# A change to a kernel

A Trainium2 kernel in raw Bass. Each change is traced through the code before it is run; then its result is given, and at the end why.

## The inputs

From the reference program:

~~~python
D_MODEL = 1024
BATCH = 1
SEQ = 512
DEPTH = 2
HEAD_DIM = 64
MLA_HEADS = 8
MLA_NOPE = 64
MLA_ROPE = 32
MLA_V = 64
MLA_Q_LORA = 384
MLA_KV_LORA = 256
ROPE_THETA = 10000.0
MOBA_HEADS = 8
MOBA_BLOCK = 256
MOBA_TOPK = 3
MOBA_QCHUNK = 32
SB_HEADS = 16
Q_BLOCK = 128
NUM_BUCKETS = 32
MAX_DISTANCE = 128
RMS_EPS = 1e-6
D_FF = -(-8 * D_MODEL // (3 * 256)) * 256
N_EVEN = (DEPTH + 1) // 2
N_ODD = DEPTH // 2
AB_IN = MLA_Q_LORA + MLA_KV_LORA + MLA_ROPE + 3 * MOBA_HEADS * HEAD_DIM
AB_OUT = MLA_HEADS * MLA_V + MOBA_HEADS * HEAD_DIM
SB_WIDTH = SB_HEADS * HEAD_DIM
kernel_name = 'hybrid_mla_moba_stickbreaking'
_drawn_inputs = setup_inputs
def setup_inputs(seed: int = 0) -> dict:
    key = jax.random.key(seed)
    ks = jax.random.split(key, 17)
    def nrm(k, shape, fan_in):
        return jax.random.normal(k, shape, jnp.float32) * (fan_in ** -0.5)
    def gain(k, shape):
        return 1.0 + 0.05 * jax.random.normal(k, shape, jnp.float32)
    return {
        'x': jax.random.normal(ks[0], (BATCH, SEQ, D_MODEL), jnp.float32),
        'mix_pre_g': gain(ks[1], (DEPTH, D_MODEL)),
        'mix_post_g': gain(ks[2], (DEPTH, D_MODEL)),
        'ffn_pre_g': gain(ks[3], (DEPTH, D_MODEL)),
        'ffn_post_g': gain(ks[4], (DEPTH, D_MODEL)),
        'ab_w_in': nrm(ks[5], (N_EVEN, D_MODEL, AB_IN), D_MODEL),
        'mla_q_norm_g': gain(ks[6], (N_EVEN, MLA_Q_LORA)),
        'mla_w_uq': nrm(ks[7], (N_EVEN, MLA_Q_LORA, MLA_HEADS * (MLA_NOPE + MLA_ROPE)), MLA_Q_LORA),
        'mla_kv_norm_g': gain(ks[8], (N_EVEN, MLA_KV_LORA)),
        'mla_w_ukv': nrm(ks[9], (N_EVEN, MLA_KV_LORA, MLA_HEADS * (MLA_NOPE + MLA_V)), MLA_KV_LORA),
        'ab_w_out': nrm(ks[10], (N_EVEN, AB_OUT, D_MODEL), AB_OUT),
        'rel_bias': 0.5 * jax.random.normal(ks[11], (NUM_BUCKETS, MOBA_HEADS), jnp.float32),
        'sb_w_qkv': nrm(ks[12], (N_ODD, D_MODEL, 3 * SB_WIDTH), D_MODEL),
        'sb_w_out': nrm(ks[13], (N_ODD, SB_WIDTH, D_MODEL), SB_WIDTH),
        'ffn_w_gate_up': nrm(ks[14], (DEPTH, D_MODEL, 2 * D_FF), D_MODEL),
        'ffn_w_down': nrm(ks[15], (DEPTH, D_FF, D_MODEL), D_FF),
    }
def setup_inputs(seed=0):
    import zlib
    import numpy as np
    out = dict(_drawn_inputs(seed))
    spreads = {}
    factors = {}
    for name, (base, spread) in spreads.items():
        noise = np.random.default_rng([zlib.crc32(name.encode()), seed]).standard_normal(out[name].shape)
        drawn = base * np.exp(spread * noise) if base else spread * noise
        out[name] = jnp.asarray(drawn.astype(out[name].dtype))
    for name, factor in factors.items():
        out[name] = (out[name] * factor).astype(out[name].dtype)
    return out
~~~

## The kernel

This version passes the check below. Parts that the changes do not touch are left out, as marked.

~~~python
import math
from contextlib import ExitStack
import numpy as np
import concourse.bass as bass
from concourse import mybir
F32 = mybir.dt.float32
F32R = mybir.dt.float32r
BF16 = mybir.dt.bfloat16
ALU = mybir.AluOpType
ACT = mybir.ActivationFunctionType
P = 128
T = 512
TT = T // P
D = 1024
KD = D // P
# ... lines 16 to 19 left out
HD = 64
ROPE = 32
QL, KVL = 384, 256
KQ, KKV = QL // P, KVL // P
MLA_QH = HD + ROPE
MLA_SCALE = float(MLA_QH) ** -0.5
SCALE = float(HD) ** -0.5
# ... lines 27 to 29 left out
MLA_PAIRS, MOBA_PAIRS, SB_PAIRS = 4, 4, 8
# ... lines 31 to 33 left out
COL_AT = {0: 0, 1: 512, 3: 896, 2: 1024}
CW = 1280
NSLOT = 3
# ... lines 37 to 43 left out
CH_SB = CH_DN0 + 3 * KD
CH_OUT1 = CH_SB + 3 * SB_PAIRS
# ... lines 46 to 53 left out
G_MIX_PRE, G_MIX_POST, G_FFN_PRE, G_FFN_POST, G_Q, G_KV, G_ROWS = 0, 16, 32, 48, 64, 67, 69
# ... lines 55 to 60 left out
def bucket_onehot():
    rel = 511 - np.arange(640)
    exact = NBUCKET // 2
    big = exact + (np.log(np.maximum(rel, exact).astype(np.float32) / np.float32(exact))
# ... lines 65 to 78 left out
def layer0_items():
    groups = []
# ... lines 81 to 90 left out
def bass_hybrid_two_layers(nc, x, mix_pre_g, mix_post_g, ffn_pre_g, ffn_post_g, ab_w_in,
# ... lines 92 to 95 left out
    bias_t = nc.dram_tensor("bias_by_distance", [8, P, 640], F32, kind="Internal")
    bias_row = nc.dram_tensor("bias_rows", [8, 640], F32, kind="Internal")
# ... lines 98 to 109 stand in the diff
        p, e = hh // 2, hh % 2
        if e:
            vt = groups[p + 1][-1] if p + 1 < len(groups) else None
            return [vt] + (groups[p + 2][0:2] if p + 2 < len(groups) else [None, None])
        if p + 1 >= len(groups):
            return [None] * 3
        g = groups[p + 1]
        return [g[2], None, g[3]] if len(g) == 5 else [g[2], None, None]
    ctx = ExitStack()
    with ctx:
        def sem(name):
# ... lines 121 to 153 stand in the diff
            oAh = sb(at0, "oA_hi", [P, 4, T], F32R)
            oAl = sb(at0, "oA_lo", [P, 4, T], F32R)
# ... lines 156 to 170 left out
            with ExitStack() as s:
                mq = [sb(s, f"mla_{n}", [P, 2, T], F32R) for n in ("q_hi", "q_lo")] \
# ... lines 173 to 180 left out
                r_kv = sb(s, "r_kv", [P, T])
# ... lines 182 to 193 left out
        with ExitStack() as s:
# ... lines 195 to 198 left out
            lsp = sb(s, "softplus", [P, 2, CW])
            nsh = sb(s, "nsp_hi", [P, 2, CW], F32R)
# ... lines 201 to 206 stand in the diff
            return ps[:, b, :]
        def banks(b):
            return ps[:, b:b + 3, :].rearrange("p b n -> p (b n)")
        SC, PT, O_BANK, P_BANK = banks(0), banks(3), 6, 7
# ... lines 211 to 213 left out
        raw_in = [sem(f"raw_in{n}") for n in range(NSLOT)]
# ... lines 215 to 217 left out
        w_hi, w_lo, w_used = sem("w_hi_done"), sem("w_lo_done"), sem("w_used")
# ... lines 219 to 239 left out
        pj_mm, pj_read, pj_hi, pj_lo = sem("proj_product"), sem("proj_bank_read"), sem("proj_hi"), sem("proj_lo")
        rp_odd = sem("rope_odd_rows")
        rp_sw, rp_cos, rp_sin, rp_done = sem("rope_swapped"), sem("rope_cos"), sem("rope_sin"), sem("rope_done")
        kr_hi, kr_lo = sem("k_rope_hi"), sem("k_rope_lo")
# ... lines 244 to 256 left out
        c_done, w_exp, sw_hi, sw_lo = sem("stick_sums"), sem("stick_exp"), sem("stick_hi"), sem("stick_lo")
        sv_done, so_hi_s, so_lo_s = sem("sb_pv_done"), sem("sb_o_hi"), sem("sb_o_lo")
        so_read = sem("sb_o_bank_read")
# ... lines 260 to 267 left out
        def load(sp, c, src, kt, cols, stride=None):
            if c.c0 >= NSLOT:
                sp.wait_ge(w_lo, c.n - NSLOT + 1)
# ... lines 271 to 284 left out
        def split_hi(act, c, also=None):
            if c.c0 >= CH_END:
                return
            if also:
                act.wait_ge(*also)
            act.wait_ge(raw_in[c.slot], 16 * (c.turn + 1))
            if c.c0 >= NSLOT:
                act.wait_ge(w_used, c.n - NSLOT + 1)
            w = width(c.c0)
            act.activation(wh[:, c.slot, 0:w], raw[:, c.slot, 0:w], ACT.Copy).then_inc(w_hi, 1)
        def split_lo(dve, c):
            if c.c0 >= CH_END:
                return
            dve.wait_ge(w_hi, c.n + 1)
            w = width(c.c0)
            dve.tensor_tensor(wl[:, c.slot, 0:w], raw[:, c.slot, 0:w], wh[:, c.slot, 0:w].bitcast(F32),
                              ALU.subtract).then_inc(w_lo, 1)
# ... lines 302 to 305 left out
        def project(pe, o, c, kt, stride, at, m, xh, xl, first=0, total=None, x_ready=None, inside=None,
                    inside_at=None):
            total = total or kt
            for k in range(kt):
# ... lines 310 to 312 left out
                last = mm3(o, wh[:, c.slot, s], wl[:, c.slot, s], xh[:, first + k, :], xl[:, first + k, :],
# ... lines 314 to 324 left out
        def stat_pe(pe, k, b, added, last=None, h=None):
# ... lines 326 to 349 left out
        def stat_dve(dve, k, b, dst, h=None):
            dve.wait_ge(st_rms, k + 1)
            nc.vector.reciprocal(rinv[:, span(h)], rms[:, span(h)]).then_inc(st_rinv, 1)
            dve.wait_ge(st_rinv, k + 1)
            if k:
                dve.wait_ge(st_bc, k)
            for t in tokens(h):
                last = nc.vector.tensor_scalar(diag[:, t, :], ident[:, :], rinv[:, t:t + 1], None, ALU.mult)
            last.then_inc(st_diag, 1)
            if dst is not None:
                stat_copy_dve(dve, k, b, dst)
        def stat_copy_dve(dve, k, b, dst):
            dve.wait_ge(st_bc, k + 1)
            nc.vector.tensor_copy(dst[:, :], bank(b)).then_inc(st_r, 1)
# ... lines 364 to 402 left out
        def f_pe(pe, chunks, fn, n, operands, f0, b):
# ... lines 404 to 407 left out
            for c, kt in chunks:
                pe.wait_ge(w_lo, c.n + 1)
                for k in range(kt):
                    s = slice(k * P, (k + 1) * P)
                    xh, xl = operands(pe, at)
                    last = mm3(bank(b), wh[:, c.slot, s], wl[:, c.slot, s], xh, xl,
# ... lines 414 to 426 left out
        def f_act_half(act, product, b, h, n, added, last=False):
# ... lines 428 to 447 left out
        OUT_BANKS = {CH_OUT0: (7, 0, 1, 2, 6), CH_OUT1: (7, 6, 0, 1, 2)}
# ... lines 449 to 451 left out
        def out_part(pe, ch, n, o_at, k0, k1):
            c = Chunk(ch + n)
            if k0 == 0:
                pe.wait_ge(w_lo, c.n + 1)
            for k in range(k0, k1):
                s = slice(k * P, (k + 1) * P)
                last = mm3(bank(OUT_BANKS[ch][n]), wh[:, c.slot, s], wl[:, c.slot, s], *o_at(k),
                           start=(k == 0), stop=(k == KD - 1))
            if k1 == KD:
                last.then_inc(w_used, 1)
# ... lines 462 to 736 left out
        def dn_sp(sp, ch, w):
            def tile(n0, i):
                for (c, kt), (k0, _) in zip(dn_chunks(ch, n0, i), DN_PARTS):
                    rows = w[k0 * P:(k0 + kt) * P, :]
# ... lines 741 to 902 left out
        ROPE_ROWS = slice(HD, HD + ROPE)
        ODD_ROPE = slice(HD - ROPE, HD)
        k_rope = logits[:, 1, 0:T]
        def rope_rows_dve(dve, x, number, scaled, rows=ROPE_ROWS):
            dve.wait_ge(*scaled)
            if number:
                dve.wait_ge(rp_done, number)
            nc.vector.stream_shuffle(rt[rows, 0, :], x[rows, :],
                                     [(j + ROPE // 2) % ROPE for j in range(ROPE)]).then_inc(rp_sw, 1)
        def rope_rows_pool(pool, x, number, scaled, rows=ROPE_ROWS):
            pool.wait_ge(*scaled)
            if number:
                pool.wait_ge(rp_done, number)
            nc.gpsimd.tensor_tensor(rt[rows, 1, :], x[rows, :], cs[rows, 0, :], ALU.mult).then_inc(rp_cos, 1)
            pool.wait_ge(rp_sw, number + 1)
            nc.gpsimd.tensor_tensor(rt[rows, 0, :], rt[rows, 0, :], cs[rows, 1, :], ALU.mult).then_inc(rp_sin, 1)
            pool.wait_ge(rp_cos, number + 1)
            pool.wait_ge(rp_sin, number + 1)
            if number == 0:
                x = k_rope
                nc.gpsimd.tensor_tensor(x[ODD_ROPE, :], rt[rows, 0, :], rt[rows, 1, :], ALU.add).then_inc(rp_odd, 1)
                pool.wait_ge(rp_odd, 1)
            nc.gpsimd.tensor_tensor(x[rows, :], rt[rows, 0, :], rt[rows, 1, :], ALU.add).then_inc(rp_done, 1)
        tiles = [tf[:, 0, :], tf[:, 1, :], diag[:, :, :].rearrange("p t n -> p (t n)")]
        def scaled_tile(it):
            return tiles[n_tf(it) % 3]
# ... lines 929 to 936 left out
        def head_of(it):
            return 2 * it[1] + it[2]
        def item_pe(pe, it):
            if it is None:
                return
            kind, p, e, c, first, last = it
            n = order[it[:3]]
            c = Chunk(c) if c is not None else None
            if n >= 7:
                pe.wait_ge(pj_read, n)
            elif n >= 5:
                pe.wait_ge(pj_read, n - 3)
            elif n == 4:
                pe.wait_ge(st_r, ST_R[N_CKV])
            if kind == "vt":
                pe.wait_ge(pj_read, n)
            if first:
                pe.wait_ge(w_lo, c.n + 1)
# ... lines 955 to 967 left out
            mm.then_inc(w_used if last else pj_mm, 1)
        split_at = {}
        for n, it in enumerate(items):
# ... lines 971 to 974 left out
        for it in items:
# ... lines 976 to 983 left out
        def qk_dst(it):
            kind, p, e = it[:3]
            if kind == "mq":
                rows = slice(0, P if e else MLA_QH)
# ... lines 988 to 994 left out
        def buffer_free(eng, it):
            kind, p, e = it[:3]
            if kind[0] == "m":
                h = head_of(it)
                if h >= 2 and kind in ("mq", "mk"):
                    eng.wait_ge(sc_done, 3 * (h - 1))
            elif kind in ("bq", "bk"):
# ... lines 1002 to 1007 stand in the diff
        def item_split_dve(dve, it):
            if it is not None and split_at[it[:3]] is not None:
                split_lo(dve, Chunk(split_at[it[:3]]))
        def item_act(act, it):
            if it is None:
                return
            kind, p, e, c, first, last = it
# ... lines 1015 to 1017 left out
            if kind == "vt":
# ... lines 1019 to 1022 left out
                a, b = v_views(vh, p % 2)
                act.activation(a, src[:, :, 0, :], ACT.Copy)
# ... lines 1025 to 1031 stand in the diff
                return
            (hi, _), rows = qk_dst(it)
# ... lines 1034 to 1040 stand in the diff
                return
            kind, p, e, c, first, last = it
            n = order[it[:3]]
            item_done(dve, it)
            if kind[0] == "m":
                rows = slice(0, MLA_QH if kind == "mq" and e == 0 else P)
                r = r_q if kind == "mq" else r_kv
                scale = MLA_SCALE if kind == "mq" else 1.0
            else:
                rows, r, scale = slice(0, P), r_pre, SCALE if kind == "bq" else 1.0
            vt_before = [i for i in items[:n] if i[0] == "vt"]
            if vt_before:
                dve.wait_ge(pj_mm, inner_order[vt_before[-1][:3]] + 1)
            for i in items[:n]:
                if i[0] != "vt" and tf_of[i[:3]] == tf_of[it[:3]] - 3 and i[:3] in lo_order:
                    dve.wait_ge(pj_lo, lo_order[i[:3]] + 1)
            nc.vector.scalar_tensor_tensor(scaled_tile(it)[rows, :], bank(item_bank(it))[rows, :], scale, r[rows, :],
                                           ALU.mult, ALU.mult).then_inc(pj_read, 1)
            if swap:
# ... lines 1060 to 1066 stand in the diff
                return
            kind, p, e, c, first, last = it
# ... lines 1069 to 1071 left out
            if kind == "vt":
                src = bank(item_bank(it)).rearrange("p (t h n) -> p t h n", t=TT, h=2)
                for x in range(2):
                    ins = nc.vector.tensor_tensor(v_views(vl, p % 2)[x], src[:, :, x, :],
                                                  v_views(vh, p % 2)[x].bitcast(F32), ALU.subtract)
                ins.then_inc(pj_read, 1)
                return
            if kind == "mk":
                for rows, b in mk_dst(p):
                    ins = nc.vector.tensor_tensor(mq[3][rows, b, :], scaled_tile(it)[rows, :],
                                                  mq[2][rows, b, :].bitcast(F32), ALU.subtract)
                ins.then_inc(pj_lo, 1)
                return
            (hi, lo), rows = qk_dst(it)
# ... lines 1086 to 1095 stand in the diff
            p, e = hh // 2, hh % 2
            pe.wait_ge(pj_lo, 1 + max(lo_order[("mk", p, 0)], lo_order[("mq", p, e)]) if p < MLA_PAIRS
                       else 1 + lo_order[("bk", p, 0)])
# ... lines 1099 to 1104 stand in the diff
                rows, b, kb, (qh, ql, kh, kl) = slice(0, P), e, k_buf(p, e), mq
            else:
                rows, b, kb, (qh, ql, kh, kl) = slice(HD * e, HD * e + HD), p % 2, p % 2, bq
            for i in (3, 1, 2, 0):
                w, at, q = P * (i + 1), ROW_AT[i], slice(i * P, (i + 1) * P)
                mm = mm3(SC[:, at:at + w], qh[rows, b, q], ql[rows, b, q], kh[rows, kb, 0:w], kl[rows, kb, 0:w],
                         start=(i != 0), stop=True)
                if i != 2:
                    mm.then_inc(sc_done, 1)
        def scores_dve(dve, hh):
# ... lines 1115 to 1126 left out
            for x, i in enumerate((3, 1, 2, 0)):
# ... lines 1128 to 1130 left out
                ins = nc.vector.tensor_tensor_reduce(logits[:, b, at:at + w], SC[:, at:at + w], add[:, T - w:T], 1.0,
                                                     -3.0e38, ALU.add, ALU.max, mx[:, b, i:i + 1])
            ins.then_inc(sc_read, 1)
            dve.wait_ge(sc_read, hh + 1)
            nc.vector.tensor_scalar(nmx[:, b, :], mx[:, b, :], -1.0, None, ALU.mult).then_inc(mx_neg, 1)
        def exp_act(act, hh):
            b = hh % 2
            act.wait_ge(mx_neg, hh + 1)
            for i in (3, 1, 2, 0):
                w, at = P * (i + 1), ROW_AT[i]
                ins = act.activation(logits[:, b, at:at + w], logits[:, b, at:at + w], ACT.Exp,
                                     bias=nmx[:, b, i:i + 1], accum_out=den[:, b, i:i + 1])
            ins.then_inc(e_done, 1)
        def den_dve(dve, hh):
            dve.wait_ge(e_done, hh + 1)
            nc.vector.reciprocal(rden[:, hh % 2, :], den[:, hh % 2, :]).then_inc(den_inv, 1)
        def norm_act(act, hh):
            b = hh % 2
            act.wait_ge(den_inv, hh + 1)
            for i in (3, 1, 2, 0):
                w, at = P * (i + 1), ROW_AT[i]
                ins = act.activation(logits[:, b, at:at + w], logits[:, b, at:at + w], ACT.Copy,
                                     scale=rden[:, b, i:i + 1])
            ins.then_inc(p_done, 1)
# ... lines 1155 to 1161 stand in the diff
                for i in range(j, TT):
                    mm = nc.tensor.transpose(PT[:, COL_AT[j] + (i - j) * P:COL_AT[j] + (i - j + 1) * P],
                                             logits[:, hh % 2, ROW_AT[i] + j * P:ROW_AT[i] + (j + 1) * P], ident[:, :])
# ... lines 1165 to 1179 left out
            return mm
        def pv_pe(pe, hh):
# ... lines 1182 to 1188 stand in the diff
        def out0_at(k):
            return oh[k], ol[k]
        def o_act(act, p):
            act.wait_ge(pv_done, 2 * p + 2)
            act.activation(oh[p], bank(O_BANK), ACT.Copy).then_inc(o_hi, 1)
# ... lines 1194 to 1200 stand in the diff
            return c
        def sb_bank(p, j):
            return {(0, 0): 6, (0, 1): 7, (0, 2): 5, (1, 0): 4, (1, 1): 3}.get((p, j), P_BANK) \
                if isinstance(p, int) else P_BANK
# ... lines 1205 to 1209 left out
        def early(p):
            return isinstance(p, int) and p <= 1
        def sb_read(p, j):
            if isinstance(p, int) and p == 0:
                return (1, 2, 3, 6)[j]
            if early(p) and j < 2:
                return (4, 5)[j]
            if isinstance(p, int) and p == SB_PAIRS - 1 and j == 3:
                return 4 * p + 4
            return 4 * p + (0, 2, 3, 5)[j]
# ... lines 1220 to 1225 left out
        def sb_project(pe, p, j, inside=None, inside_at=None):
            if not (early(p) and j < 2):
                pe.wait_ge(qj_read, (sb_read(p - 1, 2), sb_read(p, 0), 5 if early(p)
                                     else sb_read(p, 1))[j])
            c = sb_chunk(p, j)
            pe.wait_ge(w_lo, c.n + 1)
            project(pe, bank(sb_bank(p, j)), c, KD, P, 0, P, uh, ul, inside=inside, inside_at=inside_at)\
                .then_inc(w_used, 1)
        def sb_vt_pe(pe, p, par):
            pe.wait_ge(qj_read, sb_read(p, 2))
            if not early(p):
                pe.wait_ge(so_read, 2 * p - 2)
            elif p == 1:
                pe.wait_ge(qj_read, sb_read(0, 3))
# ... lines 1240 to 1243 left out
        def sb_q_act(act, p, par):
            act.wait_ge(qj_read, sb_read(p, 0))
            if not early(p):
                act.wait_ge(z_done, 2 * p - 2)
            act.activation(sq[0][:, par, :], sb_tile(p, 0), ACT.Copy).then_inc(qj_hi, 1)
        def sb_k_act(act, p, par):
            act.wait_ge(qj_read, sb_read(p, 1))
            if not early(p):
                act.wait_ge(z_done, 2 * p - 2)
            act.activation(sq[2][:, par, :], sb_tile(p, 1), ACT.Copy).then_inc(qj_hi, 1)
# ... lines 1254 to 1256 left out
        def sb_v_act(act, p, par):
# ... lines 1258 to 1261 left out
            for e in range(2):
                ins = act.activation(v_part(par, e, 0), src[:, :, e, :], ACT.Copy)
            ins.then_inc(qj_hi, 1)
        def sb_scale(dve, p, j):
            dve.wait_ge(w_used, sb_chunk(p, j).n + 1)
            if isinstance(p, int) and (p == 0 or (p == 1 and j < 2)):
                if (p, j) == (0, 2):
                    dve.wait_ge(qj_lo, 2)
            else:
                dve.wait_ge(qj_mm, p if j == 2 else p - 1)
                dve.wait_ge(qj_lo, (2 * p, 2 * p + 1, 2 * p + 1)[j])
            nc.vector.scalar_tensor_tensor(sb_tile(p, j), bank(sb_bank(p, j)), -SCALE if j == 0 else 1.0,
                                           r_pre[:, :], ALU.mult, ALU.mult).then_inc(qj_read, 1)
# ... lines 1275 to 1282 left out
        def sb_v_dve(dve, p, par):
            dve.wait_ge(qj_hi, sb_hi(p, 3))
            src = bank(O_BANK).rearrange("p (t h n) -> p t h n", t=TT, h=2)
            for e in range(2):
                ins = nc.vector.tensor_tensor(v_part(par, e, 1), src[:, :, e, :], v_part(par, e, 0).bitcast(F32),
                                              ALU.subtract)
            ins.then_inc(qj_read, 1)
        def z_block(par, e, j, lhs, rhs, start):
            rows, at = slice(HD * e, HD * e + HD), COL_AT[j]
# ... lines 1292 to 1317 left out
        def z_act_exp(act, p, e):
            hh = p * 2 + e
            act.wait_ge(z_done, hh + 1)
            if not (isinstance(p, int) and p == 0):
                act.wait_ge(sw_lo, hh - 1)
# ... lines 1323 to 1334 left out
        def ns_dve_hi(dve, p, e):
            hh = p * 2 + e
            dve.wait_ge(ns_f, hh + 1)
            if not (isinstance(p, int) and p == 0):
                dve.wait_ge(c_done, hh - 1)
            nc.vector.tensor_copy(nsh[:, e, :], lsp[:, e, :]).then_inc(ns_hi, 1)
# ... lines 1341 to 1359 left out
        def w_dve(dve, p, e):
            dve.wait_ge(w_exp, p * 2 + e + 1)
            if not (isinstance(p, int) and p == 0):
                dve.wait_ge(sv_done, 2 * p - 1 + e)
            nc.vector.tensor_copy(swh[:, e, :], lsp[:, e, :]).then_inc(sw_hi, 1)
        def stick_lo(eng, op, p, e):
# ... lines 1366 to 1372 stand in the diff
                pe.wait_ge(so_read, p * 2 + 1)
            for j in range(TT):
                w, at = T - P * j, COL_AT[j]
                for n, x in enumerate((swh, swl)):
                    mm = nc.tensor.matmul(bank(b)[:, P * j:T], sv[:, par, e, j, :], x[:, e, at:at + w],
                                          start=(j == 0 and n == 0), stop=(j == TT - 1 and n == 1),
                                          skip_group_check=True)
            mm.then_inc(sv_done, 1)
# ... lines 1381 to 1384 left out
        def sb_o_act(act, p, e, b):
            act.wait_ge(sv_done, p * 2 + e + 1)
            act.activation(so_at(soh, p, e), bank(b)[head_rows(e), :], ACT.Copy)
            if not (isinstance(p, int) and p == 0):
                act.wait_ge(so_lo_s, p * 2 + e - 1)
            act.activation(sqt[head_rows(e), :], bank(b)[head_rows(1 - e), :], ACT.Copy).then_inc(so_hi_s, 1)
        def sb_o_read(dve, p, e, b):
            dve.wait_ge(so_hi_s, p * 2 + e + 1)
            if not (isinstance(p, int) and p == 0):
                dve.wait_ge(so_lo_s, p * 2 + e - 1)
            nc.vector.tensor_tensor(acc[head_rows(e), :], bank(b)[head_rows(e), :], so_at(soh, p, e).bitcast(F32),
                                    ALU.subtract).then_inc(so_read, 1)
        def sb_o_dve(dve, p, e):
            dve.wait_ge(so_read, p * 2 + e + 1)
            nc.vector.tensor_tensor(so_at(sol, p, e), acc[head_rows(e), :], sqt[head_rows(e), :], ALU.add)\
                .then_inc(so_lo_s, 1)
        def out1_at(k):
            return soh[:, k, :], sol[:, k, :]
        def sb_pair_pe(pe, p, par, first=False, q_next=True, last=False):
            q = 1 - par
            if not first:
# ... lines 1406 to 1452 stand in the diff
            w_act(act, p, 0)
            w_act(act, p, 1)
            if not last:
                sb_v_act(act, p + 1, q)
                if q_next:
# ... lines 1458 to 1502 stand in the diff
            with eng.Fori(0, (SB_PAIRS - 4) // 2) as i:
                pair(eng, i * 2 + 2, 0)
                pair(eng, i * 2 + 3, 1)
            pair(eng, SB_PAIRS - 2, 0, q_next=False)
# ... lines 1507 to 1509 left out
        def _(sp):
# ... lines 1511 to 1526 left out
            for rows in (ROPE_ROWS, ODD_ROPE):
                sp.dma_start(cs[rows, :, :], rope_d.rearrange("a r t -> r a t")).then_inc(tables_in, 16)
            for p in range(MLA_PAIRS):
                c = Chunk(CH_MLA + 2 * p)
                sp.wait_ge(w_lo, c.n - NSLOT + 1)
# ... lines 1532 to 1537 left out
                sp.wait_ge(w_lo, c.n - NSLOT + 1)
# ... lines 1539 to 1564 left out
        def _(pool):
            nc.gpsimd.memset(ones[:, :], 1.0).then_inc(tri_ready, 1)
            pool.wait_ge(tri_ready, 1)
            nc.gpsimd.memset(eps_t[:, :], EPS).then_inc(tri_ready, 1)
# ... lines 1569 to 1596 left out
            pool.wait_ge(sq_added, AD0[N_CKV + 1])
# ... lines 1598 to 1630 left out
        def _(act):
# ... lines 1632 to 1636 left out
            for k in range(KD):
                act.wait_ge(h_ready, k + 1)
                act.activation(uh[:, k, :], hT[:, k, :], ACT.Copy, scale=gains[:, k:k + 1]).then_inc(uh_ready, 1)
                if k in (1, KD - 1):
                    split_hi(act, Chunk(1 if k == 1 else 2))
            for t in range(TT):
# ... lines 1643 to 1645 left out
                act.activation(junk[:, :], xt[:, t, :], ACT.Square, accum_out=ssx[:, t:t + 1]).then_inc(ssx_ready, 1)
# ... lines 1647 to 1652 left out
            act.activation(big[:, :], tri_f[:, :], ACT.Copy, scale=-NEG).then_inc(tri_r_ready, 1)
# ... lines 1654 to 1656 left out
            for n in range(len(IN_TILES)):
# ... lines 1658 to 1662 left out
                k, first = lat_norm[n]
# ... lines 1664 to 1668 left out
                act.activation(hi[:, m, :], tf[:, n % 2, :], ACT.Copy,
                               scale=gains[:, lat_gain[n]:lat_gain[n] + 1]).then_inc(lat_hi, 1)
# ... lines 1671 to 1676 stand in the diff
                rows = ODD_ROPE if b else ROPE_ROWS
# ... lines 1678 to 1691 stand in the diff
                    item_act(act, it)
                if hh % 2:
                    item_act(act, a)
# ... lines 1695 to 1701 left out
                if hh + 2 < NH0:
                    exp_act(act, hh + 2)
                if hh % 2 == 0:
                    item_act(act, a)
# ... lines 1706 to 1712 stand in the diff
                    o_act(act, hh // 2)
            def out_last_half(ch, k):
# ... lines 1715 to 1740 left out
        def _(dve):
            split_lo(dve, Chunk(0))
            dve.wait_ge(x_tr, 1)
            nc.vector.tensor_copy(hT[:, 0, :], bank(0)).then_inc(h_ready, 1)
            dve.wait_ge(gains_tr, 1)
            nc.vector.tensor_copy(gains[:, :], bank(7)[:, 0:G_ROWS]).then_inc(gains_ready, 1)
            dve.wait_ge(gains_ready, 1)
            for k in range(KD + 1):
                if 0 < k < KD:
                    dve.wait_ge(x_tr, k + 1)
                    nc.vector.tensor_copy(hT[:, k, :], bank(k)).then_inc(h_ready, 1)
# ... lines 1752 to 1768 left out
            for n in range(len(IN_TILES)):
# ... lines 1770 to 1774 left out
                rows = slice(0, P) if n < 5 else ROPE_ROWS
# ... lines 1776 to 1781 left out
                if n < 5:
# ... lines 1783 to 1786 left out
                    nc.vector.scalar_tensor_tensor(lo[:, m, :], tf[:, n % 2, :],
                                                   gains[:, lat_gain[n]:lat_gain[n] + 1],
                                                   hi[:, m, :].bitcast(F32), ALU.mult, ALU.subtract)\
                        .then_inc(lat_ready, 1)
            dve.wait_ge(tables_in, 32)
# ... lines 1792 to 1828 stand in the diff
                    den_dve(dve, hh + 1)
                probs_dve(dve, hh)
                if hh % 2:
                    item_split_dve(dve, a)
                else:
# ... lines 1834 to 1840 stand in the diff
                item_scale(dve, c)
                if hh % 2 == 0:
                    item_lo(dve, a)
# ... lines 1844 to 1850 stand in the diff
            out_dve(dve, CH_OUT0)
            res_dve(dve, 0, 0, N_POST_A0, G_MIX_POST, G_FFN_PRE, CH_GU0)
# ... lines 1853 to 1882 left out
        def _(pe):
# ... lines 1884 to 1891 left out
            nc.tensor.transpose(bank(7)[:, 0:G_ROWS], graw[:, :], ident[0:G_ROWS, 0:G_ROWS]).then_inc(gains_tr, 1)
# ... lines 1893 to 1902 left out
            for n in range(2, len(IN_TILES)):
                cols = IN_TILES[n][1]
                c = Chunk(CH_IN + n)
                pe.wait_ge(w_lo, c.n + 1)
                project(pe, bank(n)[0:cols, :], c, KD, P, 0, cols, uh, ul).then_inc(w_used, 1)
# ... lines 1908 to 1915 left out
            item_pe(pe, items[0])
            pe.wait_ge(st_r, ST_R[N_CQ])
            stat_pe(pe, N_CKV, 6, (sq_added, AD0[N_CKV + 1]))
# ... lines 1919 to 1930 stand in the diff
                item_pe(pe, a)
                if hh + 2 < NH0:
                    scores_pe(pe, hh + 2)
                item_pe(pe, b)
                if hh == NH0 - 3:
                    pe.wait_ge(pj_read, len(items))
# ... lines 1937 to 1956 left out
            sb_project(pe, 1, 1, lambda: spread_pe(pe, N_SB, 0), 0)
            pe.wait_ge(st_r, ST_R[N_SB])
            z_first(pe, 0)
            sb_vt_pe(pe, 0, 0)
# ... lines 1961 to 1967 stand in the diff
_INS = ['x', 'mix_pre_g', 'mix_post_g', 'ffn_pre_g', 'ffn_post_g', 'ab_w_in', 'mla_q_norm_g', 'mla_w_uq',
        'mla_kv_norm_g', 'mla_w_ukv', 'ab_w_out', 'rel_bias', 'sb_w_qkv', 'sb_w_out', 'ffn_w_gate_up', 'ffn_w_down']
# ... lines 1970 to 1988 left out
~~~

## The check

Each version is built for the chip and then run in the instruction-level simulator with its race detector on. The run must end, and the outputs must be finite and agree with the reference within bounds. A version can fail by a data race, a semaphore race, a deadlock, NaN or inf, wrong values, a read of memory that it has not written, or a refusal by the build. The simulator fills memory that was never written with NaN and refuses most reads of bytes that still belong to an earlier tile.

## Change 1, to the kernel above

~~~diff
--- before.py
+++ after.py
@@ -98,12 +98,14 @@
     groups = layer0_items()
     items = [it for g in groups for it in g]
     order = {it[:3]: n for n, it in enumerate(items)}
+    read_at = {it[:3]: n + 1 for n, it in enumerate(items[0:4] + items[5:7] + [items[4]] + items[7:])}
+    vector_items = [it for g in groups for it in ([g[1], g[0]] + g[2:] if g[0][0] == "mq" else g)]
     split_order = {}
-    for it in items:
+    for it in vector_items:
         if it[0] not in ("mv", "bv"):
             split_order[it[:3]] = len(split_order)
     inner_order = {}
-    for it in items:
+    for it in items[0:4] + [items[5], items[4]] + items[6:]:
         if not it[5]:
             inner_order[it[:3]] = len(inner_order)
     def slots_of_step(hh):
@@ -121,33 +123,6 @@
             return ctx.enter_context(nc.semaphore(name))
         def sb(stack, name, shape, dt=F32):
             return stack.enter_context(nc.sbuf_tensor(name, shape, dt))
-        hT = sb(ctx, "residual", [P, KD, T])
-        with ExitStack() as s:
-            h_tok = sb(s, "h_tokens", [P, KD, T])
-        uh = sb(ctx, "u_hi", [P, KD, T], F32R)
-        with ExitStack() as s:
-            F = sb(s, "block_out", [P, KD, T])
-        ul = sb(ctx, "u_lo", [P, KD, T], F32R)
-        raw = sb(ctx, "w_raw", [P, NSLOT, 1024])
-        wh = sb(ctx, "w_hi", [P, NSLOT, 1024], F32R)
-        wl = sb(ctx, "w_lo", [P, NSLOT, 1024], F32R)
-        ident = sb(ctx, "ident", [P, P])
-        ones = sb(ctx, "ones", [P, P])
-        tri_f = sb(ctx, "tri_f", [P, P])
-        negtri = sb(ctx, "negtri", [P, P], F32R)
-        negones = sb(ctx, "negones", [P, P], F32R)
-        identb = sb(ctx, "identb", [P, P], BF16)
-        big = sb(ctx, "big", [P, P], BF16)
-        gains = sb(ctx, "gains", [P, G_ROWS])
-        r_pre = sb(ctx, "r_pre", [P, T])
-        acc = sb(ctx, "sq_sum", [P, T])
-        sqt = sb(ctx, "sq_tile", [P, T])
-        diag = sb(ctx, "diag", [P, TT, P])
-        tf = sb(ctx, "tf", [P, 2, T])
-        rms = sb(ctx, "rms", [P, TT])
-        rinv = sb(ctx, "rinv", [P, TT])
-        ssx = sb(ctx, "ssx", [P, TT])
-        eps_t = sb(ctx, "eps", [P, 1])
         with ExitStack() as at0:
             vh = sb(at0, "v_hi", [P, 2, TT, 192], F32R)
             vl = sb(at0, "v_lo", [P, 2, TT, 192], F32R)
@@ -201,6 +176,34 @@
             nsl = sb(s, "nsp_lo", [P, 2, CW], F32R)
             swh = sb(s, "stick_hi", [P, 2, CW], F32R)
             swl = sb(s, "stick_lo", [P, 2, CW], F32R)
+        sb(ctx, "stage_buffers", [P, 27680])
+        hT = sb(ctx, "residual", [P, KD, T])
+        with ExitStack() as s:
+            h_tok = sb(s, "h_tokens", [P, KD, T])
+        uh = sb(ctx, "u_hi", [P, KD, T], F32R)
+        with ExitStack() as s:
+            F = sb(s, "block_out", [P, KD, T])
+        ul = sb(ctx, "u_lo", [P, KD, T], F32R)
+        raw = sb(ctx, "w_raw", [P, NSLOT, 1024])
+        wh = sb(ctx, "w_hi", [P, NSLOT, 1024], F32R)
+        wl = sb(ctx, "w_lo", [P, NSLOT, 1024], F32R)
+        ident = sb(ctx, "ident", [P, P])
+        ones = sb(ctx, "ones", [P, P])
+        tri_f = sb(ctx, "tri_f", [P, P])
+        negtri = sb(ctx, "negtri", [P, P], F32R)
+        negones = sb(ctx, "negones", [P, P], F32R)
+        identb = sb(ctx, "identb", [P, P], BF16)
+        big = sb(ctx, "big", [P, P], BF16)
+        gains = sb(ctx, "gains", [P, G_ROWS])
+        r_pre = sb(ctx, "r_pre", [P, T])
+        acc = sb(ctx, "sq_sum", [P, T])
+        sqt = sb(ctx, "sq_tile", [P, T])
+        diag = sb(ctx, "diag", [P, TT, P])
+        tf = sb(ctx, "tf", [P, 2, T])
+        rms = sb(ctx, "rms", [P, TT])
+        rinv = sb(ctx, "rinv", [P, TT])
+        ssx = sb(ctx, "ssx", [P, TT])
+        eps_t = sb(ctx, "eps", [P, 1])
         ps = ctx.enter_context(nc.psum_tensor("banks", [P, 8, T], F32))
         brow = logits[0:8, 0, 0:640]
         def bank(b):
@@ -1002,6 +1005,8 @@
                 eng.wait_ge(sc_done, 3 * 2 * max(p - 1, MLA_PAIRS))
             if kind == "vt" and p >= 2:
                 eng.wait_ge(pv_done, 2 * (p - 1))
+        def keys_first(b, c):
+            return (c, b) if b is not None and b[0] == "mq" else (b, c)
         def item_split_act(act, it):
             if it is not None and split_at[it[:3]] is not None:
                 split_hi(act, Chunk(split_at[it[:3]]), ukv(split_at[it[:3]]))
@@ -1025,7 +1030,7 @@
                 act.activation(b, src[:, :, 1, :], ACT.Copy).then_inc(pj_hi, 1)
                 return
             if kind == "mk":
-                act.wait_ge(pj_read, order[it[:3]] + 1)
+                act.wait_ge(pj_read, read_at[it[:3]])
                 for rows, b in mk_dst(p):
                     ins = act.activation(mq[2][rows, b, :], scaled_tile(it)[rows, :], ACT.Copy)
                 ins.then_inc(pj_hi, 1)
@@ -1034,7 +1039,7 @@
             if kind == "mq":
                 act.wait_ge(rp_done, head_of(it) + 2)
             else:
-                act.wait_ge(pj_read, order[it[:3]] + 1)
+                act.wait_ge(pj_read, read_at[it[:3]])
             act.activation(hi, scaled_tile(it)[rows, :], ACT.Copy).then_inc(pj_hi, 1)
         def item_scale(dve, it, swap=True):
             if it is None or it[0] == "vt":
@@ -1060,7 +1065,7 @@
                 item_swap(dve, it)
         def item_swap(dve, it):
             if it[0] == "mq":
-                rope_rows_dve(dve, scaled_tile(it), head_of(it) + 1, (pj_read, order[it[:3]] + 1),
+                rope_rows_dve(dve, scaled_tile(it), head_of(it) + 1, (pj_read, read_at[it[:3]]),
                               ODD_ROPE if it[2] else ROPE_ROWS)
         def item_lo(dve, it):
             if it is None:
@@ -1086,10 +1091,10 @@
             nc.vector.tensor_tensor(lo, scaled_tile(it)[rows, :], hi.bitcast(F32), ALU.subtract).then_inc(pj_lo, 1)
         def item_pool(pool, it):
             if it is not None and it[0] == "mq":
-                rope_rows_pool(pool, scaled_tile(it), head_of(it) + 1, (pj_read, order[it[:3]] + 1),
+                rope_rows_pool(pool, scaled_tile(it), head_of(it) + 1, (pj_read, read_at[it[:3]]),
                                ODD_ROPE if it[2] else ROPE_ROWS)
         lo_order = {}
-        for it in items:
+        for it in vector_items:
             if it[0] in ("mq", "mk", "bq", "bk"):
                 lo_order[it[:3]] = len(lo_order)
         def scores_pe(pe, hh):
@@ -1099,6 +1104,8 @@
             if hh == 0:
                 pe.wait_ge(kr_lo, 1)
                 pe.wait_ge(pad_ready, 6)
+            if hh == 3:
+                pe.wait_ge(kr_lo, 2)
             if hh:
                 pe.wait_ge(sc_read, hh)
             if p < MLA_PAIRS:
@@ -1155,7 +1162,7 @@
         def probs_pe(pe, hh):
             pe.wait_ge(p_done, hh + 1)
             if hh == 0:
-                pe.wait_ge(pj_read, 7)
+                pe.wait_ge(pj_read, read_at[items[6][:3]])
             if hh:
                 pe.wait_ge(pt_lo, hh)
             for j in range(TT):
@@ -1182,7 +1189,7 @@
             p, e = hh // 2, hh % 2
             pe.wait_ge(pt_lo, hh + 1)
             if e == 0:
-                pe.wait_ge(pj_read, order[("vt", p, 0)] + 1)
+                pe.wait_ge(pj_read, read_at[("vt", p, 0)])
                 if p:
                     pe.wait_ge(o_lo, p)
             values(bank(O_BANK), (vh, vl), p % 2, e, pth, ptl, 0).then_inc(pv_done, 1)
@@ -1194,7 +1201,7 @@
         def o_dve(dve, p):
             dve.wait_ge(o_hi, p + 1)
             nc.vector.tensor_tensor(ol[p], bank(O_BANK), oh[p].bitcast(F32), ALU.subtract).then_inc(o_lo, 1)
-        LAST_O_BANKS = (3, 4)
+        LAST_O_BANKS = (2, 3)
         def sb_chunk(p, j):
             c = Chunk(CH_SB + j)
             c.turn, c.n = c.turn + p, c.n + p * 3
@@ -1366,7 +1373,7 @@
             eng.wait_ge(sw_hi, p * 2 + e + 1)
             op(swl[:, e, :], lsp[:, e, :], swh[:, e, :].bitcast(F32), ALU.subtract).then_inc(sw_lo, 1)
         def sb_pv_pe(pe, p, par, e, b, v_read):
-            pe.wait_ge(sw_lo, 2 * SB_PAIRS if isinstance(p, int) and p == SB_PAIRS - 1 else p * 2 + e + 1)
+            pe.wait_ge(sw_lo, p * 2 + e + 1)
             if e == 0:
                 pe.wait_ge(qj_read, v_read)
             elif b == O_BANK:
@@ -1406,47 +1413,55 @@
                 sb_pv_pe(pe, p - 1, q, 0, O_BANK, sb_read(p, 3))
             if last:
                 pe.wait_ge(so_lo_s, 2 * p - 2)
-                out_part(pe, CH_OUT1, 0, out1_at, 3, 5)
+                out_part(pe, CH_OUT1, 0, out1_at, 3, 6)
             elif not first:
                 sb_project(pe, p + 1, 1)
             if not first:
                 sb_pv_pe(pe, p - 1, q, 1, O_BANK, None)
             if last:
-                out_part(pe, CH_OUT1, 0, out1_at, 5, 6)
-                pe.wait_ge(so_lo_s, 2 * p)
-                out_part(pe, CH_OUT1, 1, out1_at, 0, 7)
+                pe.wait_ge(so_read, 2 * p)
+                out_part(pe, CH_OUT1, 1, out1_at, 0, 6)
             else:
                 sb_project(pe, p + 1, 2)
             c_pe(pe, p, 0)
+            if first:
+                sb_project(pe, p + 2, 0)
             c_pe(pe, p, 1)
             if last:
+                pe.wait_ge(so_lo_s, 2 * p)
                 pe.wait_ge(w_exp, 2 * SB_PAIRS - 1)
-                out_part(pe, CH_OUT1, 2, out1_at, 0, 5)
-                for e in range(2):
-                    sb_pv_pe(pe, p, par, e, LAST_O_BANKS[e], sb_read(p, 3))
+                out_part(pe, CH_OUT1, 2, out1_at, 0, 3)
+                sb_pv_pe(pe, p, par, 0, LAST_O_BANKS[0], sb_read(p, 3))
+                out_part(pe, CH_OUT1, 2, out1_at, 3, 6)
+                sb_pv_pe(pe, p, par, 1, LAST_O_BANKS[1], None)
                 return
             sb_vt_pe(pe, p + 1, q)
             if q_next:
-                sb_project(pe, p + 2, 0)
+                if not first:
+                    sb_project(pe, p + 2, 0)
             else:
                 pe.wait_ge(so_lo_s, 6)
                 out_part(pe, CH_OUT1, 0, out1_at, 0, 3)
             z_pair_pe(pe, p + 1, q)
         def sb_pair_act(act, p, par, first=False, q_next=True, last=False):
             q = 1 - par
-            if not first:
+            if first:
+                split_hi(act, sb_chunk(p + 2, 0))
+            else:
                 z_act_exp(act, p, 0)
                 sb_o_act(act, p - 1, 0, O_BANK)
             z_act_exp(act, p, 1)
             if not first:
                 z_act_ln(act, p, 0)
+            if last:
+                sb_o_act(act, p - 1, 1, O_BANK)
             z_act_ln(act, p, 1)
             if not last:
-                split_hi(act, sb_chunk(p + 2, 0))
                 if not first:
+                    split_hi(act, sb_chunk(p + 2, 0))
                     sb_k_act(act, p + 1, q)
                 split_hi(act, sb_chunk(p + 2, 1))
-            if not first:
+            if not (first or last):
                 sb_o_act(act, p - 1, 1, O_BANK)
             if not last:
                 split_hi(act, sb_chunk(p + 2, 2))
@@ -1458,45 +1473,54 @@
                     sb_q_act(act, p + 2, par)
         def sb_pair_dve(dve, p, par, first=False, q_next=True, last=False):
             q = 1 - par
-            if not first:
+            if first:
+                split_lo(dve, sb_chunk(p + 2, 0))
+            else:
                 z_dve_clamp(dve, p, 0)
                 sb_o_read(dve, p - 1, 0, O_BANK)
             z_dve_clamp(dve, p, 1)
             if not first:
                 sb_o_dve(dve, p - 1, 0)
                 z_dve(dve, p, 0)
-                ns_dve_hi(dve, p, 0)
+                if last:
+                    sb_o_read(dve, p - 1, 1, O_BANK)
                 if not last:
                     sb_scale(dve, p + 1, 1)
+                ns_dve_hi(dve, p, 0)
                 ns_dve_lo(dve, p, 0)
             z_dve(dve, p, 1)
             ns_dve_hi(dve, p, 1)
             if not (first or last):
                 sb_k_dve(dve, p + 1, q)
-            if not first:
+            if not (first or last):
                 sb_o_read(dve, p - 1, 1, O_BANK)
             ns_dve_lo(dve, p, 1)
             if not first:
                 sb_o_dve(dve, p - 1, 1)
             if not last:
-                split_lo(dve, sb_chunk(p + 2, 0))
+                if not first:
+                    split_lo(dve, sb_chunk(p + 2, 0))
                 sb_scale(dve, p + 1, 2)
                 split_lo(dve, sb_chunk(p + 2, 1))
                 split_lo(dve, sb_chunk(p + 2, 2))
+            if first:
+                sb_scale(dve, p + 2, 0)
             w_dve(dve, p, 0)
+            if last:
+                stick_lo(dve, nc.vector.tensor_tensor, p, 0)
             w_dve(dve, p, 1)
             if last:
                 stick_lo(dve, nc.vector.tensor_tensor, p, 1)
             else:
-                if q_next:
+                if q_next and not first:
                     sb_scale(dve, p + 2, 0)
                 sb_v_dve(dve, p + 1, q)
                 if q_next:
                     sb_q_dve(dve, p + 2, par)
         def sb_pair_pool(pool, p, par, first=False, q_next=True, last=False):
-            stick_lo(pool, nc.gpsimd.tensor_tensor, p, 0)
             if not last:
-                stick_lo(pool, nc.gpsimd.tensor_tensor, p, 1)
+                for e in range(2):
+                    stick_lo(pool, nc.gpsimd.tensor_tensor, p, e)
         def sb_turns(eng, pair):
             pair(eng, 0, 0, first=True)
             pair(eng, 1, 1)
@@ -1671,6 +1695,7 @@
                 square(act, tf[:, n % 2, :], first, k)
             act.wait_ge(brow_out, 16)
             act.dma_start(bias_t.ap(), bias_row.ap().unsqueeze(1).to_broadcast([8, P, 640])).then_inc(skew_out, 16)
+            item_split_act(act, items[0])
             stat_act(act, N_CKV, 6, KVL)
             act.wait_ge(rp_done, 1)
             for b in range(3):
@@ -1678,14 +1703,16 @@
                 ins = act.activation(mq[2][rows, b, :], k_rope[rows, :], ACT.Copy)
             ins.then_inc(kr_hi, 1)
             load_functions(act, EXP_SET)
-            for n, it in enumerate(items[0:5]):
-                item_act(act, it)
-                item_split_act(act, it)
-                if n == 2:
-                    exp_act(act, 0)
+            item_act(act, items[1])
+            item_act(act, items[0])
+            item_split_act(act, items[3])
+            item_act(act, items[2])
+            exp_act(act, 0)
             norm_act(act, 0)
+            item_act(act, items[4])
+            item_split_act(act, items[4])
             exp_act(act, 1)
-            before = items[5:7]
+            before = keys_first(*items[5:7])
             for hh in range(NH0):
                 a, b, c = slots_of_step(hh)
                 for it in before:
@@ -1706,7 +1733,7 @@
                     item_act(act, b)
                 item_split_act(act, b)
                 item_split_act(act, c)
-                before = (b, c) if hh % 2 else ()
+                before = keys_first(b, c) if hh % 2 else ()
                 if hh == NH0 - 2:
                     split_hi(act, Chunk(CH_OUT0 + AHEAD))
                 if hh % 2:
@@ -1792,37 +1819,43 @@
             rope_rows_dve(dve, tf[:, 1, :], 0, (in_scaled, 6))
             stat_copy_dve(dve, N_CQ, 6, r_q)
             dve.wait_ge(st_r, 2)
+            item_split_dve(dve, items[0])
             item_scale(dve, items[0], False)
-            stat_dve(dve, N_CKV, 6, r_kv)
+            stat_dve(dve, N_CKV, 6, None)
+            item_swap(dve, items[0])
+            stat_copy_dve(dve, N_CKV, 6, r_kv)
             dve.wait_ge(st_r, 3)
-            item_swap(dve, items[0])
             dve.wait_ge(rp_cos, 1)
             item_scale(dve, items[1])
+            def rope_lo(b):
+                rows = ODD_ROPE if b else ROPE_ROWS
+                return nc.vector.tensor_tensor(mq[3][rows, b, :], k_rope[rows, :], mq[2][rows, b, :].bitcast(F32),
+                                               ALU.subtract)
             dve.wait_ge(kr_hi, 1)
-            for b in range(3):
-                rows = ODD_ROPE if b else ROPE_ROWS
-                ins = nc.vector.tensor_tensor(mq[3][rows, b, :], k_rope[rows, :], mq[2][rows, b, :].bitcast(F32),
-                                              ALU.subtract)
-            ins.then_inc(kr_lo, 1)
-            for n in (0, 2, 4):
-                if n == 2:
-                    for it in items[2:4]:
-                        item_scale(dve, it)
-                    scores_dve(dve, 0)
-                for it in items[n:min(n + 2, 5)]:
-                    item_lo(dve, it)
-                if n == 4:
-                    den_dve(dve, 0)
-                for it in items[n:min(n + 2, 5)]:
-                    item_split_dve(dve, it)
-            scores_dve(dve, 1)
+            rope_lo(0)
+            rope_lo(1).then_inc(kr_lo, 1)
+            item_scale(dve, items[2])
+            item_lo(dve, items[1])
+            item_lo(dve, items[0])
+            item_scale(dve, items[3])
+            rope_lo(2).then_inc(kr_lo, 1)
+            item_split_dve(dve, items[3])
+            item_lo(dve, items[2])
+            scores_dve(dve, 0)
             for it in items[5:7]:
                 item_scale(dve, it)
-            before = items[5:7]
+            den_dve(dve, 0)
+            item_lo(dve, items[4])
+            item_split_dve(dve, items[4])
+            scores_dve(dve, 1)
+            before = keys_first(*items[5:7])
             for hh in range(NH0):
                 a, b, c = slots_of_step(hh)
                 for it in before:
                     item_lo(dve, it)
+                early = hh % 2 == 0 and a is not None and a[0] == "mq"
+                if early:
+                    item_scale(dve, a)
                 if hh % 2:
                     item_lo(dve, a)
                 if hh + 1 < NH0:
@@ -1834,7 +1867,8 @@
                     if hh:
                         o_dve(dve, hh // 2 - 1)
                     item_split_dve(dve, a)
-                    item_scale(dve, a)
+                    if not early:
+                        item_scale(dve, a)
                 if hh + 2 < NH0:
                     scores_dve(dve, hh + 2)
                 item_scale(dve, b)
@@ -1844,7 +1878,7 @@
                     item_lo(dve, b)
                 item_split_dve(dve, b)
                 item_split_dve(dve, c)
-                before = (b, c) if hh % 2 else ()
+                before = keys_first(b, c) if hh % 2 else ()
                 if hh == NH0 - 2:
                     split_lo(dve, Chunk(CH_OUT0 + AHEAD))
             o_dve(dve, NH0 // 2 - 1)
@@ -1919,12 +1953,12 @@
             pe.wait_ge(lat_ready, 5)
             item_pe(pe, items[1])
             spread_pe(pe, N_CKV, 6)
-            for n in range(2, 7):
+            for n in (2, 3, 5):
                 item_pe(pe, items[n])
-                if n == 3:
-                    scores_pe(pe, 0)
-                if n == 4:
-                    scores_pe(pe, 1)
+            scores_pe(pe, 0)
+            item_pe(pe, items[4])
+            item_pe(pe, items[6])
+            scores_pe(pe, 1)
             for hh in range(NH0):
                 a, b, c = slots_of_step(hh)
                 probs_pe(pe, hh)
@@ -1961,7 +1995,8 @@
             z_first(pe, 1)
             sb_turns(pe, sb_pair_pe)
             out_part(pe, CH_OUT1, 0, out1_at, 6, 7)
-            out_part(pe, CH_OUT1, 2, out1_at, 5, 7)
+            out_part(pe, CH_OUT1, 1, out1_at, 6, 7)
+            out_part(pe, CH_OUT1, 2, out1_at, 6, 7)
             out_pe(pe, CH_OUT1, 2, 2, N_POST_A1, out1_at, (so_lo_s, 2 * SB_PAIRS), (7, 7, 7))
             gu_pe(pe, CH_GU1, 1, N_FFN1)
             last_pe(pe)
~~~

### Trace

1. Hunks in order.
- Order tables: `read_at`, `vector_items`; `split_order`, `inner_order`, `lo_order` reordered.
- SBUF: permanent tensors move behind the stage stacks, after a reserve `stage_buffers [P, 27680]`.
- `keys_first`; pj_read waits use `read_at`. `scores_pe` gains `kr_lo` 2 at head 3.
- `probs_pe` and `pv_pe` waits; `LAST_O_BANKS` (3,4) to (2,3); `sb_pv_pe` sw_lo wait.
- Stick pair bodies on PE, ACT, DVE, Pool: part ranges, read positions, chunk (p+2,0) in the first pair.
- Layer-0 starts on ACT, DVE, PE; `early` scale; out parts at the tail.

2. SBUF. In bytes per partition: hT, uh, ul 49152; raw, wh, wl 36864; five 128-wide F32/F32R tensors 2560; identb and big 512; gains 276; r_pre, acc, sqt 6144; diag 2048; tf 4096; rms, rinv, ssx 48; eps 4. Sum 101704. The reserve is 27680*4 = 110720. Total 212424 against about 208 KiB (about 212,800), so about 400 remain; rounding small tensors to 32 adds 88. It fits. `h_tok` still aliases `uh` and `F` aliases `ul`. Whether each closed stage stays within 110720 depends on omitted allocations. The old layout limited it to about 111200, so only a narrow band would spill into `residual`. No printed line shows a spill.

3. Order of pj_read. The slot code gives MLA groups of five: mq0, mk, mq1, mv, vt. DVE now reads items 0,1,2,3, then 5,6, then vt0 through `item_lo(dve, items[4])`. `read_at` gives 1,2,3,4,5,6 and 7 for vt0. In the loop: 7 (early scale), 8, vt1 (9), 10, 11. This matches n+1.

4. Order of pj_mm. PE issues 0,1,2,3,5, scores 0, 4, 6, and `inner_order` lists 5 before 4. With items 2 and 3 last on their chunks, the indices are 0:0, 1:1, 5:2, 4:3, 6:4. Scaling item 5 waits for vt0 through `inner_order[vt_before[-1][:3]] + 1` = 4. PE reaches vt0 after scores 0, which need pj_lo 2. DVE issues lo of items 1 and 0 before that, so there is no circle.

5. Order of pj_hi and pj_lo. ACT runs items 1,0,2,4, then mk1, mq10. `vector_items` gives mk 0, mq0 1, mq1 2, vt 3, and `lo_order` is mk, mq0, mq1. Scale 3 reuses item 0's tile and waits pj_lo 2; both lo's are already issued. Scale 6 needs pj_lo 3, and lo 2 precedes it. Agreed.

6. Is bank release too weak in `probs_pe`, now 6 instead of 7? The missing count is the vt0 read. In `item_pe`, n == 4 waits `st_r` of N_CKV, the statistic in bank 6, so vt0 sits in bank 6, outside PT 3..5. `pv_pe` waits `read_at[("vt",0,0)]` = 7 before writing O_BANK 6. Items 5 and 6 wait 2 and 3, the reads of items 1 and 2. The exact `item_bank` lines are omitted, but these waits fit.

7. Weight splits. ACT and DVE now split only for items 0, 3, 4, where the old start walked 0..4. If `split_at` of item 1 or 2 names a chunk, w_lo stalls. If item 4's split is the chunk that item 6 needs, DVE would sit in scale 6 before it. The table is omitted. A placement one item after each last use (chunks at 0, 3, 4) suits the new code: item 6's chunk is split at item 3, before scores 0. ACT and DVE agree with each other. This stays an open risk.

8. Rope. DVE swaps item 0 before `stat_copy_dve(N_CKV)`. It waits rp_done 1, which Pool makes from in_scaled and rp_sw 1, both earlier. The diag tile becomes a target only for item 2, after that copy's st_bc wait. `rope_lo(0)` and `rope_lo(1)` raise kr_lo to 1, and `rope_lo(2)` to 2. Heads 0 and 1 need the first two buffers; the third is first read by head 3, which waits 2. `k_rope` lies in logits[:,1], and `rope_lo(2)` is issued before `scores_dve(1)` overwrites it.

9. Early scale, head 0: DVE waits for PE's item 7. PE needs p_done 1 (norm 0, before the loop), pj_read 6 for probs, then pj_read 7 from vt0's lo; all are earlier. Head 2: p_done 3 follows `den_dve(2)` in DVE trip 1, pt_lo 2 comes from trip 1, and item 12 needs pj_read 12, reached in trip 1. The position of norm 2 on ACT is omitted. The last MLA group behaves alike; for MoBA groups `a[0]` is not mq. The local name `early` lives in the DVE body and shadows the function only there, where nothing calls it.

10. First stick pair. Chunk (2,0) is split first; it needs the use of (1,0), which came before. PE projects (2,0) between c 0 and c 1, after qj_read 7, scale (1,2), which needs no c sum. DVE then scales (2,0) before `w_dve`, waiting qj_mm 1 and qj_lo 4. The qj_read sequence stays 7, 8, 9. A middle pair moves `sb_scale(p+1,1)` ahead of `ns_dve_hi`; PE projects it before c of p. No cycle.

11. Last pair, p = 7. `out_part(0,3,6)` needs pairs up to 5: so_lo_s 12 covers it. Out part 1 uses bank 6 after so_read 14, which follows so_hi_s 14, hence both readers. Does moving the O read up block? ACT issues ln 0, then O(6,1); PE issued pv(6,1) after so_read 13 and sw_lo 14, with no need of new ns values. It proceeds. Parts reading k = 6 come after so_lo_s 14.

12. sw_lo is now incremented by DVE for both heads of pair 7. Could DVE's 15 overtake Pool's 14? `z_act_exp(7,1)` waits sw_lo 14 before ACT's w_exp 15, which DVE waits for. The producers are ordered, so the wait 15 names one increment.

13. Banks 2 and 3. Pv head 0 writes bank 2 after w_exp 15, when head 0's sums in 0..2 are read. Pv head 1 writes bank 3 after sw_lo 16, which follows w_exp 16. OUT_BANKS later puts n = 4 on bank 2. Its weight chunk needs the slot of n = 1, freed only at k1 == KD, and k = 7 needs so_lo_s 16. By then bank 2 has been read. The PSUM page of the Trainium skill treats bank × quadrant sharing as an error, and this chain keeps the accesses apart.

14. Forecast. No printed line gives a fault. The riskiest new access is pv head 0 in bank 2, closed by `pe.wait_ge(w_exp, 2 * SB_PAIRS - 1)` and, afterwards, so_lo_s 16. What could still fail is the omitted `split_at` table, as a deadlock, or a stage larger than the reserve. A pass is expected.

Verdict before the run: it passes the check (chance of passing: 79 in 100).

### Result

The version passed the check. It also gave the right result on a Trainium2 chip.

## Why change 1 passed

A near version failed with a data race:

~~~text
PsumBankConflict: PSUM bank conflict (core 0): PE WRITE(banks) and the earlier Activation READ(banks) both use PSUM bank 4, partitions 0-31, and nothing orders them: the earlier instruction is Activation instruction #622 and engine PE is only synchronized with Activation instructions through #621.
Prior Instruction I-2209 : ACT Activation wait:S[stick_sums]>=16 out=[dt.float32@softplus_set+1280:[[2560, 128], [1, 1280]]] in=[dt.float32@banks_set+1536:[[4096, 128], [1, 1280]], 0, -1, 0] func=ActivationFunctionType.Exp  update:S[stick_exp]++1
[cut]
~~~

From that version to this one:

~~~diff
--- before.py
+++ after.py
@@ -1202,5 +1202,5 @@
             dve.wait_ge(o_hi, p + 1)
             nc.vector.tensor_tensor(ol[p], bank(O_BANK), oh[p].bitcast(F32), ALU.subtract).then_inc(o_lo, 1)
-        LAST_O_BANKS = (4, 3)
+        LAST_O_BANKS = (2, 3)
         def sb_chunk(p, j):
             c = Chunk(CH_SB + j)
@@ -1997,5 +1997,5 @@
             out_part(pe, CH_OUT1, 0, out1_at, 6, 7)
             out_part(pe, CH_OUT1, 1, out1_at, 6, 7)
-            out_part(pe, CH_OUT1, 2, out1_at, 5, 7)
+            out_part(pe, CH_OUT1, 2, out1_at, 6, 7)
             out_pe(pe, CH_OUT1, 2, 2, N_POST_A1, out1_at, (so_lo_s, 2 * SB_PAIRS), (7, 7, 7))
             gu_pe(pe, CH_GU1, 1, N_FFN1)
~~~

The easiest place to break is PE's first value product of the last pair. Before the change, `sb_pv_pe` made that pair wait for sw_lo 16, so both heads' exponentials had been read out of PSUM and `LAST_O_BANKS` of (3, 4) was safe. The change lowers head 0's wait to `p * 2 + e + 1`, 15. Of the waits that bear on this pair's exponentials, only `pe.wait_ge(w_exp, 2 * SB_PAIRS - 1)`, also 15, and that sw_lo wait then stand before the write.

w_exp 15 covers head 0's sums in banks 0 to 2. Head 1's sums stay in banks 3 to 5 until w_exp 16. So head 0 must keep out of banks 3 to 5, and `LAST_O_BANKS = (2, 3)` gives it bank 2. Head 1's bank 3 follows sw_lo 16, which follows sw_hi 16 and w_exp 16.

The near version had (4, 3). Its message names a read from `banks_set+1536`, 1280 wide, which is banks 3 to 5, waiting stick_sums 16, while PE is ordered only through #621. That is head 1's exponential against a PE write in bank 4. The message does not name the PE instruction, but (4, 3) sends head 0's product to bank 4 with only the count of 15 before it, while head 1's product goes to bank 3 and no entry of `OUT_BANKS` is 4.

The rule, from the message and the PSUM page, is that accesses to one bank and quadrant by two engines must be ordered.

The near version's `5, 7` would also add k = 5 twice, since the pair body already covers 3 to 6. That is not run.

The trace in hindsight. Step 13 decided it: bank 2 is covered by w_exp 15 and bank 3 by sw_lo 16, exactly the gap the near version fell into. Steps 11 and 12 support it with so_read 14 and sw_lo 14 before 15. Step 2's stage sizes, step 4's "items 2 and 3 last on their chunks", step 6's bank of vt0, step 7's `split_at`, step 8's third key buffer and step 9's place of norm 2 rested on left-out lines. The run settles the doubts of steps 2 and 7: neither an overlap of the reserve nor a stalled split appeared. The trace did not check the k ranges of part 2, which run 0 to 3, 3 to 6, 6 to 7 and, in `out_pe`, 7 to 8.

To carry over. When a wait before a PSUM write is lowered from the last reader's count to an earlier one, list which banks each reader covers and check that the new target bank lies only among those already read. When a split accumulation moves its cut points, check that the k ranges still join without overlap.
